# A change to a kernel

A Trainium2 kernel in raw Bass. Each change is traced through the code before it is run; then its result is given, and at the end why.

## The inputs

From the reference program:

~~~python
D_MODEL = 1024
BATCH = 1
SEQ = 1024
DEPTH = 1
GRID_W = 64
CTX_LEN = 256
RET_HEADS = 4
RET_DV = D_MODEL // (2 * RET_HEADS)
RET_DK = RET_DV // 2
HG_HEADS = 4
HG_DV = D_MODEL // (2 * HG_HEADS)
HG_DK = HG_DV
RET_QK_W = RET_HEADS * RET_DK
RET_V_W = RET_HEADS * RET_DV
HG_K_W = HG_HEADS * HG_DK
HG_V_W = HG_HEADS * HG_DV
PROJ_WIDTHS = (RET_QK_W, RET_QK_W, RET_V_W, RET_V_W, HG_K_W, HG_K_W, HG_K_W, HG_V_W, HG_V_W)
PROJ_W = sum(PROJ_WIDTHS)
CHUNK = 64
ROPE_BASE = 10000.0
EPS = 1e-6
N_EXPERTS = 32
TOP_K = 4
D_FF = D_MODEL
SWIGLU_LIMIT = 7.0
SWIGLU_ALPHA = 1.702
MOE_BLOCK = 128
kernel_name = "hybrid_retention_hgrn2_moe_dit"
_drawn_inputs = setup_inputs
def setup_inputs(seed: int = 0) -> dict:
    key = jax.random.key(seed)
    ks = jax.random.split(key, 20)
    f32 = jnp.float32
    sd = D_MODEL ** -0.5
    nrm = lambda k, s: jax.random.normal(k, s, f32)
    return {
        "x": nrm(ks[0], (BATCH, SEQ, D_MODEL)),
        "c": nrm(ks[1], (BATCH, D_MODEL)),
        "ctx": nrm(ks[2], (BATCH, CTX_LEN, D_MODEL)),
        "c_ctx": nrm(ks[3], (D_MODEL,)),
        "w_ada": nrm(ks[4], (DEPTH, D_MODEL, 6 * D_MODEL)) * sd,
        "b_ada": nrm(ks[5], (DEPTH, 6 * D_MODEL)) * 0.02,
        "norm_mix_w": 1.0 + 0.02 * nrm(ks[6], (DEPTH, D_MODEL)),
        "norm_ffn_w": 1.0 + 0.02 * nrm(ks[7], (DEPTH, D_MODEL)),
        "w_in": nrm(ks[8], (DEPTH, D_MODEL, PROJ_W)) * sd,
        "w_out": nrm(ks[9], (DEPTH, D_MODEL, D_MODEL)) * sd,
        "hg_lb": nrm(ks[10], (DEPTH + 1, 2, HG_K_W)) * 0.5,
        "hg_norm_w": 1.0 + 0.02 * nrm(ks[11], (DEPTH, HG_DV)),
        "router_w": nrm(ks[12], (DEPTH, D_MODEL, N_EXPERTS)) * sd,
        "router_b": nrm(ks[13], (DEPTH, N_EXPERTS)) * 0.01,
        "w1": nrm(ks[14], (DEPTH, N_EXPERTS, D_MODEL, 2 * D_FF)) * sd,
        "b1": nrm(ks[15], (DEPTH, N_EXPERTS, 2 * D_FF)) * 0.02,
        "w2": nrm(ks[16], (DEPTH, N_EXPERTS, D_FF, D_MODEL)) * (D_FF ** -0.5),
        "b2": nrm(ks[17], (DEPTH, N_EXPERTS, D_MODEL)) * 0.02,
        "norm_final_w": 1.0 + 0.02 * nrm(ks[18], (D_MODEL,)),
    }
def setup_inputs(seed=0):
    import zlib
    import numpy as np
    out = dict(_drawn_inputs(seed))
    spreads = {}
    factors = {'hg_lb': 2.714,
     'hg_norm_w': 2.982,
     'router_b': 2.855,
     'b1': 6.587,
     'b2': 8.0,
     'norm_final_w': 2.874}
    for name, (base, spread) in spreads.items():
        noise = np.random.default_rng([zlib.crc32(name.encode()), seed]).standard_normal(out[name].shape)
        drawn = base * np.exp(spread * noise) if base else spread * noise
        out[name] = jnp.asarray(drawn.astype(out[name].dtype))
    for name, factor in factors.items():
        out[name] = (out[name] * factor).astype(out[name].dtype)
    return out
~~~

## The kernel

This version passes the check below. Parts that the changes do not touch are left out, as marked.

~~~python
from contextlib import ExitStack
import numpy as np
import concourse.bass as bass
from concourse import mybir
F32 = mybir.dt.float32
F32R = mybir.dt.float32r
U32 = mybir.dt.uint32
I32 = mybir.dt.int32
ALU = mybir.AluOpType
ACT = mybir.ActivationFunctionType
AX = mybir.AxisListType
P = 128
D = 1024
KT = D // P
CTX, SEQ = 256, 1024
CT, LT = CTX // P, SEQ // P
NT = CT + LT
N = CTX + SEQ
HEADS = 4
RDK = 64
HALF = RDK // 2
ADA = 6 * D
NE = 32
TOPK = 4
EPS = 1e-6
CAP = 256
LIMIT = 7.0
PARTS = SEQ // CAP
UNITS = NE + TOPK * SEQ // CAP
SLOTS = 4
WSLOT = 2048
LEVELS = [64, 32, 16, 8, 4, 2, 1]
FINE = LEVELS[2:]
O_RQ, O_RK, O_RV, O_RG, O_HQ, O_ZF, O_ZB, O_HV, O_HG = 0, 256, 512, 1024, 1536, 2048, 2560, 3072, 3584
# ... lines 35 to 59 left out
    out["experts"] = np.tile(np.arange(NE, dtype=f)[None], (P, 1))
    place = np.arange(NE * SEQ)
# ... lines 62 to 66 left out
def alone(engine, passed):
    engine.sem_inc(passed, 1)
class Steps:
    def __init__(self, engine, sem, base=0):
        self.engine, self.sem, self.base, self.n = engine, sem, base, 0
    def did(self, ins):
        self.n += 1
        ins.then_inc(self.sem, 1)
        return self.n
    def wait(self, n=None):
        self.engine.wait_ge(self.sem, self.base + (self.n if n is None else n))
    def link(self, ins):
        self.did(ins)
        self.wait()
# ... lines 81 to 83 left out
    def sb(self, name, shape, dt=F32):
        return self.ctx.enter_context(self.nc.sbuf_tensor(name, shape, dt))
    def sb_twice(self, name, shape):
        at = -(-self.nc.sbuf_base // 32) * 32
        x = self.sb(name, shape)
        return x, self.nc.alloc_sbuf_tensor_at(name + "_r", shape, F32R, offset=at)
    def ps(self, name, shape=(P, 512), dt=F32):
        return self.ctx.enter_context(self.nc.psum_tensor(name, list(shape), dt))
    def sem(self, name):
        self.sems.append(self.ctx.enter_context(self.nc.semaphore(name)))
        return self.sems[-1]
# ... lines 95 to 110 left out
        ms = t.sb("ms", [P, NT])
# ... lines 112 to 115 left out
        ones = t.sb("ones", [P, 1])
# ... lines 117 to 120 left out
        x_in = [t.sem(f"x_in{i}") for i in range(NT)]
# ... lines 122 to 124 left out
        squared = t.sem("squared")
        ms_ready = t.sem("ms_ready")
        root_ready = t.sem("root_ready")
        normed = t.sem("normed")
        turned = t.sem("turned")
# ... lines 130 to 141 left out
        slots, landed, released = keep["slots"], keep["landed"], keep["released"]
        uT, lb, oml = keep["uT"], keep["lb"], keep["oml"]
        ident = keep["ident"]
# ... lines 145 to 263 left out
        mm = pe.matmul(out, uT[:, k, tile * P:(tile + 1) * P], w[:, k, cols], start=(k == 0), stop=(k == KT - 1))
    return mm
def retention(nc, m, dram, keep):
    with ExitStack() as ctx:
# ... lines 268 to 281 left out
        sq = t.sb("r_sq", [P, P])
        ms = t.sb("r_ms", [P, LT])
# ... lines 284 to 288 left out
        tb = [t.ps(f"r_tb{i}") for i in range(2)]
# ... lines 290 to 294 left out
        s_passed = t.sem("r_s_passed")
# ... lines 296 to 301 left out
        turned, qT_ready, kT_ready, qdT_ready = t.sem("r_turned"), t.sem("r_qT_ready"), t.sem("r_kT_ready"), t.sem("r_qdT_ready")
        s_done, st_ready = t.sem("r_s_done"), t.sem("r_st_ready")
        o_done, squared, ms_ready, root_ready, o_ready, o_out = (t.sem("r_" + x) for x in ("o_done", "squared", "ms_ready", "root_ready", "o_ready", "o_out"))
        slots, landed, released = keep["slots"], keep["landed"], keep["released"]
        uT, ident = keep["uT"], keep["ident"]
        w0 = slots[0][:].rearrange("p (k n) -> p k n", k=KT)
        w1 = slots[1][:].rearrange("p (k n) -> p k n", k=KT)
        base = 3 * KT // SLOTS
# ... lines 310 to 417 left out
        def _(v):
            v.wait_ge(trig_in, 32)
            with v.Fori(0, HEADS) as h:
# ... lines 421 to 448 left out
                U = lambda b, i: pu[i // 4][b * RDK:(b + 1) * RDK, (i % 4) * P:(i % 4 + 1) * P]
# ... lines 450 to 471 left out
def hgrn2(nc, m, dram, keep):
    with ExitStack() as ctx:
# ... lines 474 to 496 left out
        sq = t.sb("h_sq", [P, P])
        ms = t.sb("h_ms", [P, LT])
# ... lines 499 to 504 left out
        ps = [t.ps(f"h_ps{i}") for i in range(4)]
        po = t.ps("h_po")
        tb = [t.ps("h_tb"), po]
# ... lines 508 to 510 left out
        S = {x: t.sem("h_" + x) for x in names}
        slots, landed = keep["slots"], keep["landed"]
        uT, ident = keep["uT"], keep["ident"]
        W = [slots[i][:].rearrange("p (k n) -> p k n", k=KT) for i in range(3)]
# ... lines 515 to 517 left out
        RNG = [(0, CTX), (CTX, CTX + 512), (CTX + 512, N)]
# ... lines 519 to 521 left out
        PICKED = [STATES_AT + 2 * (j + 1) for j in range(HT)]
        PICKED += [PICKED[-1] + 3 * NL + 2] + [PICKED[-1] + 3 * NL + 3 + 2 * (j + 1) for j in range(HT - 1)]
        STEPS = PICKED[-1] + 1
# ... lines 525 to 527 left out
        def _(sp):
# ... lines 529 to 531 left out
            with sp.Fori(0, HEADS) as h:
                at = [sp.snap(h * P + x) for x in (O_ZF, O_ZB, O_HQ, O_HV, O_HG)]
# ... lines 534 to 550 left out
        def _(pe):
            with pe.Fori(0, HEADS) as h:
                pe.wait_ge(S["gate_ready"], h * 2)
                pe.wait_ge(landed[0], h * 32 + (L[0] + 32))
                for d in range(2):
                    for j, (a, z) in enumerate(RNG):
# ... lines 557 to 559 left out
                        for k in range(KT):
                            mm = pe.matmul(pj[n % 2][:, 0:z - a], W[0][:, k, d * P:(d + 1) * P], uT[:, k, a:z], start=(k == 0), stop=(k == KT - 1))
                        mm.then_inc(S["z_done"], 1)
                pe.wait_ge(landed[1], h * 32 + (L[1] + 32))
                for j in range(2):
                    pe.wait_ge(S["z_sig"], h * 6 + (5 + j))
                    for k in range(KT):
                        mm = pe.matmul(pj[j][:], W[1][:, k, 0:P], uT[:, k, RNG[j + 1][0]:RNG[j + 1][1]], start=(k == 0), stop=(k == KT - 1))
                    mm.then_inc(S["q_done"], 1)
                for g in range(3):
# ... lines 570 to 573 left out
                    for i in range(min(4, NT - 4 * g)):
                        mm = project(pe, pj[g % 2][:, i * P:(i + 1) * P], uT, 4 * g + i, W[1], slice(P, 2 * P))
                    mm.then_inc(S["v_done"], 1)
                pe.wait_ge(landed[2], h * 16 + (L[2] + 16))
                for g in range(2):
                    pe.wait_ge(S["v_ready"], h * 3 + (g + 2))
                    for i in range(4):
                        mm = project(pe, pj[(g + 1) % 2][:, i * P:(i + 1) * P], uT, CT + 4 * g + i, W[2], slice(0, P))
                    mm.then_inc(S["g_done"], 1)
                for d in range(2):
                    pe.wait_ge(S["dec_ready"], h * 4 + (d + 1))
                    pe.wait_ge(S["o_ready"], h * LT)
                    for g in range(3):
# ... lines 587 to 589 left out
                        for i in range(min(4, NT - 4 * g)):
                            c = 4 * g + i
                            tt = pe.transpose(tb[n % 2][:, i * P:(i + 1) * P], kdec[d][:, c * P:(c + 1) * P], ident[:])
                        tt.then_inc(S["turned"], 1)
                for d in range(2):
                    for g in range(3):
# ... lines 596 to 601 left out
                        for i in range(min(4, NT - 4 * g)):
                            c = 4 * g + i
                            mm = pe.matmul(ps[bank][:, i * P:(i + 1) * P], ktok[d][:, c, :], val[:, c, :], start=True, stop=True)
                        mm.then_inc(S["u_done"], 1)
                pe.wait_ge(S["dve"], h * STEPS + STATES_AT)
                def scores(half, i):
# ... lines 608 to 620 left out
                    for r in range(1, NM):
                        mm = pe.matmul(bank[r // 4][:, (r % 4) * P:(r % 4 + 1) * P], wk[:, r + 1, c], wq[:, r + 1, c], start=True, stop=True)
                    mm.then_inc(S["s_done"], 1)
                def output(j):
# ... lines 625 to 629 left out
                    for d in range(2):
                        mm = pe.matmul(out, qdec[d][:, j * P:(j + 1) * P], state[d][:, j, :], start=False, stop=(d == 1))
# ... lines 632 to 697 left out
        def _(g):
            with g.Fori(0, HEADS) as h:
# ... lines 700 to 702 left out
                g.tensor_tensor(c3(kdec[0]), c3(cum[0])[:, :, P - 1:P].to_broadcast((P, NT, P)), c3(cum[0]), ALU.subtract).then_inc(S["pool_sub"], 1)
                g.wait_ge(S["cumulated"], h * 2 + 2)
                g.tensor_tensor(cum[1][:], cumb[:], cum[1][:], ALU.subtract).then_inc(S["pool_sub"], 1)
                g.wait_ge(S["pool_sub"], h * 3 + 2)
                g.tensor_tensor(c3(qdec[1], 0, SEQ), c3(cumb, CTX)[:, :, P - 1:P].to_broadcast((P, LT, P)), c3(cum[1], CTX), ALU.subtract).then_inc(S["pool_sub"], 1)
                for half in range(2):
                    g.wait_ge(S["s_done"], h * LT + half * HT)
                    for l, hl in enumerate(LEVELS):
# ... lines 711 to 716 left out
                        for out, x, y in ((k4[:, :, 0], mf, fwd[:, :, 0]), (k4[:, :, 1], bwd[:, :, 1], mb),
                                          (q4[:, :, 0], mb, bwd[:, :, 0]), (q4[:, :, 1], fwd[:, :, 1], mf)):
                            g.tensor_tensor(out, x, y, ALU.subtract).then_inc(S["lev_sub"], 1)
        @block.vector
        def _(v):
# ... lines 722 to 726 left out
            v.wait_ge(S["const_in"], 48)
            with v.Fori(0, HEADS) as h:
                c = Steps(v, S["dve"], h * STEPS)
                v.wait_ge(S["logf"], h * 2)
                v.tensor_copy(bnd[:], bound[:, bass.ds(h, 1), :, :].rearrange("p a d n -> p (a d) n")).then_inc(S["bounds"], 1)
# ... lines 732 to 748 left out
                for n, (buf, by) in enumerate([(kdec[0], key[0]), (kdec[1], key[1]), (qdec[0], q), (qdec[1], q)]):
                    v.wait_ge(S["exped"], h * 6 + (n + 1))
# ... lines 751 to 768 left out
                def states():
                    v.wait_ge(S["exped"], h * 6 + 6)
                    v.wait_ge(S["o_done"], h * LT)
                    U = lambda i: ps[i // 4][:, (i % 4) * P:(i % 4 + 1) * P]
# ... lines 773 to 778 left out
                    U = lambda i: ps[(3 + i // 4) % 4][:, (i % 4) * P:(i % 4 + 1) * P]
# ... lines 780 to 783 left out
                def pick(j):
                    v.wait_ge(S["s_done"], h * LT + (j + 1))
                    c.did(v.tensor_tensor(picked[:, 0:4, :], ps[2 * (j % 2)][:].rearrange("p (r n) -> p r n", r=4), masks[:, 0:4, :], ALU.mult))
                    c.link(v.tensor_tensor(picked[:, 4:NM, :], ps[2 * (j % 2) + 1][:, 0:(NM - 4) * P].rearrange("p (r n) -> p r n", n=P), masks[:, 4:NM, :], ALU.mult))
                    if j >= 2:
                        v.wait_ge(S["o_done"], h * LT + (j - 1))
                    v.tensor_reduce(st[j % 2][:], picked[:].rearrange("p r n -> p n r"), AX.X, ALU.add).then_inc(S["st_ready"], 1)
                    v.wait_ge(S["st_ready"], h * LT + (j + 1))
                    assert c.n == PICKED[j], (c.n, j)
                def finish(half):
                    sl = slice(half * HT, half * HT + HT)
                    v.wait_ge(S["squared"], h * LT + (half + 1) * HT)
                    v.tensor_scalar(ms[:, sl], ms[:, sl], 1.0 / P, EPS, ALU.mult, ALU.add).then_inc(S["ms_ready"], 1)
                    v.wait_ge(S["root_ready"], h * 2 + (half + 1))
                    c.link(v.reciprocal(ms[:, sl], ms[:, sl]))
                    for j in range(half * HT, half * HT + HT):
                        v.scalar_tensor_tensor(o[:, j, :], po[:, (j % HT) * P:(j % HT + 1) * P], ms[:, j:j + 1], gate[:, j, :], ALU.mult, ALU.mult).then_inc(S["o_ready"], 1)
                levels(0)
                states()
                assert c.n == STATES_AT, c.n
                for j in range(HT):
                    pick(j)
                levels(1)
                pick(HT)
                finish(0)
                for j in range(HT + 1, LT):
                    pick(j)
                finish(1)
                assert c.n == STEPS, c.n
def route(nc, m, dram, keep):
    with ExitStack() as ctx:
        t = Machine(nc, ctx)
        g1, g2 = t.sb("o_g1", [P, D]), t.sb("o_g2", [P, D])
        scale, shift = t.sb("o_scale", [P, D]), t.sb("o_shift", [P, D])
        fw = t.sb("o_fw", [P, D])
        rw = t.sb("o_rw", [P, KT, NE])
        rb = t.sb("o_rb", [P, NE])
        b2 = t.sb("o_b2", [NE, D])
        earlier = t.sb("o_earlier", [P, P])
        tokens = t.sb("o_tokens", [P, LT])
# ... lines 824 to 874 stand in the diff
            for j in range(4):
                sp.dma_start(W[j], wo[:, :, j * 256:(j + 1) * 256]).then_inc(S["const_in"], 16)
            for n, dst in enumerate((g1, shift, scale, g2)):
                sp.dma_start(dst[:], dram["ada_rows"][:, n * D:(n + 1) * D].to_broadcast((P, D))).then_inc(S["const_in"], 16)
            sp.dma_start(fw[:], dram["norm_ffn_w"].to_broadcast((P, D))).then_inc(S["const_in"], 16)
            sp.dma_start(rw[:], dram["router_w"][0].rearrange("(k p) e -> p k e", p=P)).then_inc(S["const_in"], 16)
            sp.dma_start(rb[:], dram["router_b"].to_broadcast((P, NE))).then_inc(S["const_in"], 16)
            sp.dma_start(b2[:], dram["b2"][0]).then_inc(S["const_in"], 16)
            sp.dma_start(earlier[:], dram["earlier"]).then_inc(S["const_in"], 16)
# ... lines 884 to 1024 stand in the diff
            c.link(v.tensor_copy(cnt[:, 0:1], pl[0:NE, 0:1]))
# ... lines 1026 to 1032 stand in the diff
            for j in range(PARTS):
                c.did(v.tensor_scalar(mine[:, j, :], iota[:, 0:UNITS], more[:, 2, j:j + 1], more[:, 0, j:j + 1], ALU.is_equal, ALU.mult))
            c.wait()
            c.link(v.tensor_reduce(keep["own"][0:NE], mine[:].rearrange("e j u -> e u j"), AX.X, ALU.add))
            c.did(v.tensor_copy(keep["own"][NE:], keep["own"][0:NE]))
            c.did(v.tensor_scalar(units[:, 0, :], keep["own"][0:NE], ids, None, ALU.mult))
            c.did(v.tensor_scalar(units[:, 2, :], iota[:, 0:UNITS], 0.0, n_parts[:], ALU.is_equal, ALU.mult))
            c.did(v.tensor_scalar(units[:, 1, :], mine[:, 0, :], more[:, 1, 0:1], None, ALU.mult))
            c.link(v.tensor_scalar(units[:, 3, :], mine[:, 0, :], begin_all[:, 0:1], None, ALU.mult))
            for j in range(1, PARTS):
                c.did(v.scalar_tensor_tensor(units[:, 1, :], mine[:, j, :], more[:, 1, j:j + 1], units[:, 1, :], ALU.mult, ALU.add))
                c.link(v.scalar_tensor_tensor(units[:, 3, :], mine[:, j, :], begin_all[:, j:j + 1], units[:, 3, :], ALU.mult, ALU.add))
# ... lines 1045 to 1059 stand in the diff
        t = Machine(nc, ctx)
        NB = CAP // P
        PIECES, RING = 12, 4
        KH = KT // 2
        more = [t.sb_twice(f"e_slot{i}", [P, WSLOT]) for i in range(SLOTS, PIECES)]
        raw = keep["slots"] + [x[0] for x in more]
        wlo = keep["slots_r"] + [x[1] for x in more]
        whi = [t.sb(f"e_whi{i}", [P, WSLOT], F32R) for i in range(RING)]
        xhi, xlo = t.sb("e_xhi", [P, KT, CAP], F32R), t.sb("e_xlo", [P, KT, CAP], F32R)
        ahi, alo = t.sb("e_ahi", [P, KT, CAP], F32R), t.sb("e_alo", [P, KT, CAP], F32R)
        xg = [t.sb(f"e_xg{i}", [P, D]) for i in range(NB)]
        yo = t.sb("e_yo", [P, NB, D])
        glu, lin, sig = (t.sb("e_" + n, [P, NB, 256]) for n in ("glu", "lin", "sig"))
        act_rows = [t.sb(f"e_act{i}", [P, NB, 256]) for i in range(2)]
        g2 = t.sb("e_g2", [P, D])
        spark = t.sb("e_spark", [1, 1])
        b1 = t.sb("e_b1", [2 * NE, 2 * D], F32R)
        pick = t.sb("e_pick", [2 * NE, P], F32R)
        lists = t.sb("e_lists", [P, NB, 2])
        idx_next = t.sb("e_idx_next", [P, NB], U32)
        idx_mid, gate_mid = t.sb("e_idx_mid", [P, NB], U32), t.sb("e_gate_mid", [P, NB])
        idx_now = t.sb("e_idx_now", [P, NB], U32)
        hb = [t.ps(f"e_hb{i}", [P, NB, 512]) for i in range(2)]
        yb = [t.ps("e_yb", [P, NB, 512]), hb[1]]
        tb = [t.ps(f"e_tb{i}") for i in range(2)]
        names = """const_in set b1_high b1_ready lists_in mid_ready next_ready now_ready pick_ready gates_ready whi_made wlo_dve wlo_pool
        piece_done glu_ready hid_taken sig_made lin_ready act_ready turned hi_made lo_made y_taken scattered
        g_passed a_passed s_passed""".split()
        S = {n: t.sem("e_" + n) for n in names}
        w_in = [t.sem(f"e_w_in{i}") for i in range(PIECES)]
        gath = [t.sem(f"e_gath{i}") for i in range(NB)]
        ident, U, own = keep["ident"], keep["units"], keep["own"]
        FIRST, GROUPS = 4, 8
        ACT_GROUP, ROW_GROUP = [0, 1, 2, 3], [4, 5, 6, 7]
        ctx.callback(t.clear)
        block = ctx.enter_context(nc.Block())
        def units_of(e):
            return e.snap(e.value_load(U[0:1, 2 * UNITS:2 * UNITS + 1], min_val=1, max_val=UNITS - 1))
        def expert_of(e, u):
# ... lines 1099 to 1108 left out
        def rest(e, i, u, done):
            e.wait_ge(S["whi_made"], u * PIECES + (i + 1))
            e.tensor_tensor(wlo[i % PIECES][:], raw[i % PIECES][:], whi[i % RING][:].bitcast(F32), ALU.subtract).then_inc(done, 1)
        @block.sync
        def _(sp):
            sp.dma_start(g2[:], dram["ada_rows"][:, 3 * D:].to_broadcast((P, D))).then_inc(S["const_in"], 16)
            for i in range(2):
                sp.dma_start(yo[i * NE:(i + 1) * NE].rearrange("p b n -> p (b n)"), dram["b1"][0]).then_inc(S["const_in"], 16)
            def load(i, e):
                w = (dram["w1"] if i < 8 else dram["w2"])[0][bass.ds(e, 1), :, :].rearrange("a (k p) n -> p (a k) n", p=P)[:, i % 2 * KH:(i % 2 + 1) * KH, :]
                to = raw[i][:].rearrange("p (k n) -> p k n", k=KH)
                if i < 8:
                    for f in range(2):
                        col = f * D + i // 2 * 256
                        sp.dma_start(to[:, :, f * 256:(f + 1) * 256], w[:, :, col:col + 256]).then_inc(w_in[i], 16)
                else:
                    col = (i // 2 - 4) * 512
                    sp.dma_start(to, w[:, :, col:col + 512]).then_inc(w_in[i], 32)
# ... lines 1127 to 1140 left out
        def _(g):
            g.wait_ge(S["set"], NB)
            def load_lists(u):
                at = g.value_load(U[0:1, bass.ds(u + 3 * UNITS, 1)], min_val=0, max_val=NE * SEQ - CAP)
                g.dma_start(lists[:], dram["lists"][bass.ds(at, CAP), :].rearrange("(b p) c -> p b c", p=P)).then_inc(S["lists_in"], 16)
# ... lines 1146 to 1156 left out
            with g.Fori(0, n_units) as u:
# ... lines 1158 to 1163 left out
                g.wait_ge(S["turned"], u * GROUPS + FIRST)
# ... lines 1165 to 1170 left out
                g.wait_ge(S["scattered"], u * (16 * NB))
# ... lines 1172 to 1174 left out
                def scatter(nb):
                    for b in range(nb):
                        n = 1 if b < nb - 1 else 1 + NB - nb
                        g.indirect_dma_start(dram["sum"], bass.IndirectOffsetOnAxis(ap=idx_now[:, b:b + 1], axis=0), yo[:, b, :], None,
                                             compute_op=ALU.add).then_inc(S["scattered"], 16 * n)
# ... lines 1180 to 1191 left out
        def _(pe):
            n_units = units_of(pe)
            def turn_rows(g, base, loads):
# ... lines 1195 to 1202 left out
                for k in range(4):
                    tt = pe.transpose(tb[g % 2][:, k * P:(k + 1) * P], xg[b][:, (4 * hf + k) * P:(4 * hf + k + 1) * P], ident[:])
# ... lines 1205 to 1208 left out
            with pe.Fori(0, n_units) as u:
                cnt = count_of(pe, u)
                base = u * GROUPS + FIRST
                def turn_act(p, nb):
# ... lines 1213 to 1215 left out
                    for b in range(nb):
                        for q in range(2):
                            tt = pe.transpose(tb[g % 2][:, (2 * b + q) * P:(2 * b + q + 1) * P], act_rows[p % 2][:, b, q * P:(q + 1) * P], ident[:])
                    tt.then_inc(S["turned"], 1)
                def products(out, hi, lo, nb, i):
                    wait_rest(pe, i, u)
                    wh, wl = whi[i % RING][:], wlo[i][:]
                    for b in range(nb):
                        c = slice(b * P, (b + 1) * P)
                        for k in range(KH):
# ... lines 1226 to 1228 left out
                            mm = pe.matmul(out[:, b, :], lo[:, kk, c], wh[:, w], start=False, stop=(kk == KT - 1))
# ... lines 1230 to 1261 left out
        def _(act):
# ... lines 1263 to 1278 left out
            with act.Fori(0, n_units) as u:
                cnt = count_of(act, u)
                base = u * GROUPS + FIRST
# ... lines 1282 to 1309 left out
        def _(v):
# ... lines 1311 to 1319 left out
            def low_rows(r, parity, count):
                v.wait_ge(S["hi_made"], count)
                b, hf = r // 2, r % 2
                to = (slice(None), slice(4 * hf, 4 * hf + 4), slice(b * P, (b + 1) * P))
# ... lines 1324 to 1331 left out
            with v.Fori(0, n_units) as u:
                cnt = count_of(v, u)
                base = u * GROUPS + FIRST
# ... lines 1335 to 1339 left out
                def low_act(p, nb):
                    g = ACT_GROUP[p]
                    v.wait_ge(S["hi_made"], base + (g + 1))
                    to = lambda x: x[:, 2 * p:2 * p + 2, 0:nb * P].rearrange("p q (b n) -> p b q n", b=nb)
# ... lines 1344 to 1393 left out
def finish(nc, m, dram, keep):
    with ExitStack() as ctx:
        t = Machine(nc, ctx)
        x = t.sb("f_x", [P, LT, D])
        sq = t.sb("f_sq", [P, D])
        nw = t.sb("f_nw", [P, D])
        ms = t.sb("f_ms", [P, LT])
        w_in, squared, ms_ready, root_ready, inv_ready, ready, out = (t.sem("f_" + n) for n in ("w_in", "squared", "ms_ready", "root_ready", "inv_ready", "ready", "out"))
        x_in = [t.sem(f"f_x_in{i}") for i in range(LT)]
# ... lines 1403 to 1438 left out
def build(nc, dram, stages=99):
# ... lines 1440 to 1442 left out
        dram["v_rows"] = nc.dram_tensor("v_rows", [SEQ, D], F32, kind="Internal").ap()
        dram["sum"] = nc.dram_tensor("sum", [SEQ + CAP, D], F32, kind="Internal").ap()
        dram["lists"] = nc.dram_tensor("lists", [NE * SEQ, 2], F32, kind="Internal").ap()
        dram["merged"] = nc.dram_tensor("merged", [SEQ, D], F32, kind="Internal").ap()
        slots = [m.sb_twice(f"slot{i}", [P, WSLOT]) for i in range(SLOTS)]
        keep = dict(
            slots=[x[0] for x in slots], slots_r=[x[1] for x in slots],
            landed=[m.sem(f"landed{i}") for i in range(SLOTS)], released=[m.sem(f"released{i}") for i in range(SLOTS)],
            ident=m.sb("ident", [P, P]), const_in=m.sem("const_in"),
            lb=m.sb("lb", [P, 8]), oml=m.sb("oml", [P, 8]), lb_ready=m.sem("lb_ready"), emptied=m.sem("emptied"), bound_part=m.sem("bound_part"), u_ready=m.sem("u_ready"),
        )
# ... lines 1454 to 1471 left out
    arrays, dram = {}, {}
# ... lines 1473 to 1481 left out
~~~

## The check

Each version is built for the chip and then run in the instruction-level simulator with its race detector on. The run must end, and the outputs must be finite and agree with the reference within bounds. A version can fail by a data race, a semaphore race, a deadlock, NaN or inf, wrong values, a read of memory that it has not written, or a refusal by the build. The simulator fills memory that was never written with NaN and refuses most reads of bytes that still belong to an earlier tile. The race detector takes semaphore waits and drains, with what follows from them, as order. Queue order serves between TensorE's matmuls and transposes, except in the row-tile case below; on another engine it does not order a compute instruction's write after an earlier compute instruction's read, whatever the distance. It also counts as data races, when nothing orders them, two engines on one PSUM bank and 32-partition quadrant, reads included; two matmuls from different row tiles of one tiling mode into one bank and quadrant; and two Pool instructions in which different Q7 cores both read or both write the same 16 partitions, the cores being counted from each operand's start partition. A wait on an engine's compute instruction covers its earlier compute instructions. Most reads of SBUF or PSUM bytes last written under another tensor's name are refused, padding included.

## Change 1, to the kernel above

~~~diff
--- before.py
+++ after.py
@@ -824,51 +824,50 @@
         experts = t.sb("o_experts", [P, NE])
         base = t.sb("o_base", [P, NE])
         ones = t.sb("o_ones", [P, P])
-        mt = t.sb("o_mt", [P, D])
-        x = t.sb("o_x", [P, D])
-        mT = t.sb("o_mT", [P, KT, P])
-        h_ = t.sb("o_h", [P, D])
+        mt = [t.sb(f"o_mt{j}", [P, D]) for j in range(2)]
+        x = [t.sb(f"o_x{j}", [P, D]) for j in range(2)]
+        mT = [t.sb(f"o_mT{j}", [P, KT, P]) for j in range(2)]
+        h_ = t.sb("o_h", [P, LT, D])
         sq = t.sb("o_sq", [P, D])
-        ms = t.sb("o_ms", [P, 1])
-        vv = t.sb("o_v", [P, D])
+        ms = [t.sb(f"o_ms{j}", [P, 1]) for j in range(2)]
+        vv = [t.sb(f"o_v{j}", [P, D]) for j in range(2)]
         vT = t.sb("o_vT", [P, KT, P])
-        out = t.sb("o_out", [P, D])
         n_parts = t.sb("o_n_parts", [NE, 1])
-        lg = t.sb("o_lg", [P, NE])
-        top = t.sb("o_top", [P, 8])
-        topi = t.sb("o_topi", [P, 8], U32)
-        topf = t.sb("o_topf", [P, TOPK])
-        nmax = t.sb("o_nmax", [P, 1])
-        ex = t.sb("o_ex", [P, TOPK])
-        den = t.sb("o_den", [P, 1])
-        pairs = t.sb("o_pairs", [P, TOPK, 2])
-        hot = t.sb("o_hot", [P, TOPK, NE])
-        pick = t.sb("o_pick", [P, TOPK, NE])
-        sel = t.sb("o_sel", [P, NE])
-        seen = t.sb("o_seen", [P, NE])
-        dense = t.sb("o_dense", [P, NE])
-        denseT = t.sb("o_denseT", [NE, P])
-        place = t.sb("o_place", [P, NE])
-        dest = t.sb("o_dest", [P, TOPK])
-        desti = t.sb("o_desti", [P, TOPK], U32)
+        lg = t.sb("o_lg", [P, LT, NE])
+        top = t.sb("o_top", [P, LT, 8])
+        topi = t.sb("o_topi", [P, LT, 8], U32)
+        topf = t.sb("o_topf", [P, LT * TOPK])
+        ex = t.sb("o_ex", [P, LT, TOPK])
+        den = t.sb("o_den", [P, LT])
+        pairs = t.sb("o_pairs", [P, LT, TOPK, 2])
+        hot = t.sb("o_hot", [P, LT * TOPK, NE])
+        pick = t.sb("o_pick", [P, LT * TOPK, NE])
+        sel = t.sb("o_sel", [P, LT, NE])
+        seen = t.sb("o_seen", [P, LT + 1, NE])
+        dense = t.sb("o_dense", [P, LT, NE])
+        denseT = t.sb("o_denseT", [NE, LT, P])
+        place = t.sb("o_place", [P, LT, NE])
+        dest = t.sb("o_dest", [P, LT * TOPK])
+        desti = t.sb("o_desti", [P, LT * TOPK], U32)
         cnt = t.sb("o_cnt", [NE, 2])
         more = t.sb("o_more", [NE, 3, PARTS])
         units = t.sb("o_units", [NE, 4, UNITS])
         mine = t.sb("o_mine", [NE, PARTS, UNITS])
         iota = t.sb("o_iota", [NE, UNITS + 1 + 2 * PARTS])
         tb = [t.ps(f"o_tb{i}") for i in range(2)]
-        py = [t.ps(f"o_py{i}") for i in range(2)]
-        pl, pp, pd = t.ps("o_pl"), t.ps("o_pp"), t.ps("o_pd")
-        names = """const_in dve merged_in x_in turned mT_ready y_done h_ready squared ms_ready root_ready v_ready v_out
+        py = [t.ps(f"o_py{j}", [P, 2, 512]) for j in range(2)]
+        pl, pp = t.ps("o_pl"), t.ps("o_pp")
+        names = """const_in dve turned mT_ready y_done h_ready squared ms_ready root_ready v_ready
         vT_ready logits_done lg_ready top_ready exped sel_ready placed_done dense_ready denseT_done denseT_ready bias_done out_ready
-        sum_out dest_ready scattered seen_ready counted unit_step units_done v_passed g_passed s_passed""".split()
+        sum_out dest_ready scattered seen_ready counted unit_step units_done v_passed s_passed""".split()
         S = {n: t.sem("o_" + n) for n in names}
-        slots, landed, ident = keep["slots"], keep["landed"], keep["ident"]
-        W = [slots[i][:].rearrange("p (k n) -> p k n", k=KT) for i in range(4)]
+        merged_in, x_in, v_out = ([t.sem(f"o_{n}{j}") for j in range(2)] for n in ("merged_in", "x_in", "v_out"))
+        ident = keep["ident"]
+        W = [keep["slots"][i][:].rearrange("p (k n) -> p k n", k=KT) for i in range(4)]
         ctx.callback(t.clear)
         block = ctx.enter_context(nc.Block())
-        NCONST = 12
-        STEPS = 21
+        NCONST = 16
+        STEPS = 2 * 3
         @block.sync
         def _(sp):
             wo = dram["w_out"][0].rearrange("(k p) n -> p k n", p=P)
@@ -884,141 +883,170 @@
             sp.dma_start(tokens[:], dram["tokens"]).then_inc(S["const_in"], 16)
             sp.dma_start(experts[:], dram["experts"]).then_inc(S["const_in"], 16)
             sp.dma_start(iota[:], dram["unit_ids"]).then_inc(S["const_in"], 16)
-            with sp.Fori(0, LT) as i:
-                at = sp.snap(i * P)
-                sp.wait_ge(S["turned"], i * 4)
-                alone(sp, S["s_passed"])
-                sp.dma_start(mt[:], dram["merged"][bass.ds(at, P), :]).then_inc(S["merged_in"], 16)
-                sp.wait_ge(S["h_ready"], i)
-                alone(sp, S["s_passed"])
-                sp.dma_start(x[:], dram["x"][0][bass.ds(at, P), :]).then_inc(S["x_in"], 16)
-                sp.wait_ge(S["v_ready"], i + 1)
-                alone(sp, S["s_passed"])
-                sp.dma_start(dram["v_rows"][bass.ds(at, P), :], vv[:]).then_inc(S["v_out"], 16)
+            with sp.Fori(0, LT // 2) as t_:
+                at = [sp.snap(t_ * (2 * P) + j * P) for j in range(2)]
+                for j in range(2):
+                    sp.wait_ge(S["turned"], t_ * 8)
+                    alone(sp, S["s_passed"])
+                    sp.wait_ge(S["h_ready"], t_ * 2)
+                    alone(sp, S["s_passed"])
+                    sp.dma_start(mt[j][:], dram["merged"][bass.ds(at[j], P), :]).then_inc(merged_in[j], 16)
+                    sp.dma_start(x[j][:], dram["x"][0][bass.ds(at[j], P), :]).then_inc(x_in[j], 16)
+                for j in range(2):
+                    sp.wait_ge(S["v_ready"], t_ * 2 + (j + 1))
+                    alone(sp, S["s_passed"])
+                    sp.dma_start(dram["v_rows"][bass.ds(at[j], P), :], vv[j][:]).then_inc(v_out[j], 16)
+            for i in range(LT):
                 sp.wait_ge(S["out_ready"], i + 1)
-                alone(sp, S["s_passed"])
-                sp.dma_start(dram["sum"][bass.ds(at, P), :], out[:]).then_inc(S["sum_out"], 16)
-            sp.wait_ge(S["v_out"], 16 * LT)
+                sp.dma_start(dram["sum"][i * P:(i + 1) * P, :], h_[:, i, :]).then_inc(S["sum_out"], 16)
+            for j in range(2):
+                sp.wait_ge(v_out[j], 8 * LT)
             sp.wait_ge(S["sum_out"], 16 * LT)
         @block.tensor
         def _(pe):
-            pe.wait_ge(S["const_in"], 16 * (NCONST + 4))
-            with pe.Fori(0, LT) as i:
+            pe.wait_ge(S["const_in"], 16 * NCONST)
+            with pe.Fori(0, LT // 2) as t_:
+                for j in range(2):
+                    pe.wait_ge(merged_in[j], t_ * 16 + 16)
+                    for n in range(2):
+                        if j:
+                            pe.wait_ge(S["mT_ready"], t_ * 4 + (n + 1))
+                        else:
+                            pe.wait_ge(S["vT_ready"], t_ * 4)
+                        for k in range(4):
+                            tt = pe.transpose(tb[n][:, k * P:(k + 1) * P], mt[j][:, (4 * n + k) * P:(4 * n + k + 1) * P], ident[:])
+                        tt.then_inc(S["turned"], 1)
+                    pe.wait_ge(S["mT_ready"], t_ * 4 + (2 * j + 2))
+                    pe.wait_ge(S["h_ready"], t_ * 2)
+                    for c in range(4):
+                        for k in range(KT):
+                            mm = pe.matmul(py[j][:, c // 2, (c % 2) * 256:(c % 2 + 1) * 256], mT[j][:, k, :], W[c][:, k, :], start=(k == 0), stop=(k == KT - 1))
+                    mm.then_inc(S["y_done"], 1)
+                for j in range(2):
+                    pe.wait_ge(S["v_ready"], t_ * 2 + (j + 1))
+                    for n in range(2):
+                        if j:
+                            pe.wait_ge(S["vT_ready"], t_ * 4 + (n + 1))
+                        for k in range(4):
+                            tt = pe.transpose(tb[n][:, k * P:(k + 1) * P], vv[j][:, (4 * n + k) * P:(4 * n + k + 1) * P], ident[:])
+                        tt.then_inc(S["turned"], 1)
+                    pe.wait_ge(S["vT_ready"], t_ * 4 + (2 * j + 2))
+                    pe.wait_ge(S["lg_ready"], t_ * 2 + j)
+                    for k in range(KT):
+                        mm = pe.matmul(pl[:, 0:NE], vT[:, k, :], rw[:, k, :], start=(k == 0), stop=(k == KT - 1))
+                    mm.then_inc(S["logits_done"], 1)
+            pe.wait_ge(S["sel_ready"], 1)
+            pe.wait_ge(S["seen_ready"], 1 + LT)
+            pe.matmul(pp[:, 0:LT * NE], earlier[:], sel[:].rearrange("p i e -> p (i e)"), start=True, stop=False)
+            pe.matmul(pp[:, 0:LT * NE], ones[:], seen[:, 0:LT, :].rearrange("p i e -> p (i e)"), start=False, stop=True).then_inc(S["placed_done"], 1)
+            pe.wait_ge(S["dense_ready"], 1)
+            for i in range(LT):
+                tt = pe.transpose(tb[i // 4][0:NE, (i % 4) * P:(i % 4 + 1) * P], dense[:, i, :], ident[:])
+            tt.then_inc(S["denseT_done"], 1)
+            pe.wait_ge(S["denseT_ready"], 2)
+            for i in range(LT):
+                if i >= 2:
+                    pe.wait_ge(S["out_ready"], i - 1)
                 for n in range(2):
-                    if n == 0:
-                        pe.wait_ge(S["merged_in"], i * 16 + 16)
-                        pe.wait_ge(S["vT_ready"], i * 2)
-                    for k in range(4):
-                        tt = pe.transpose(tb[n][:, k * P:(k + 1) * P], mt[:, (4 * n + k) * P:(4 * n + k + 1) * P], ident[:])
-                    tt.then_inc(S["turned"], 1)
-                pe.wait_ge(S["mT_ready"], i * 2 + 2)
-                pe.wait_ge(S["out_ready"], i)
-                for j in range(4):
-                    for k in range(KT):
-                        mm = pe.matmul(py[j // 2][:, (j % 2) * 256:(j % 2 + 1) * 256], mT[:, k, :], W[j][:, k, :], start=(k == 0), stop=(k == KT - 1))
-                mm.then_inc(S["y_done"], 1)
-                pe.wait_ge(S["v_ready"], i + 1)
-                for n in range(2):
-                    for k in range(4):
-                        tt = pe.transpose(tb[n][:, k * P:(k + 1) * P], vv[:, (4 * n + k) * P:(4 * n + k + 1) * P], ident[:])
-                    tt.then_inc(S["turned"], 1)
-                pe.wait_ge(S["vT_ready"], i * 2 + 2)
-                for k in range(KT):
-                    mm = pe.matmul(pl[:, 0:NE], vT[:, k, :], rw[:, k, :], start=(k == 0), stop=(k == KT - 1))
-                mm.then_inc(S["logits_done"], 1)
-                pe.wait_ge(S["sel_ready"], i + 1)
-                pe.matmul(pp[:, 0:NE], earlier[:], sel[:], start=True, stop=False)
-                pe.matmul(pp[:, 0:NE], ones[:], seen[:], start=False, stop=True).then_inc(S["placed_done"], 1)
-                pe.wait_ge(S["dense_ready"], i + 1)
-                pe.transpose(pd[0:NE, 0:P], dense[:], ident[:]).then_inc(S["denseT_done"], 1)
-                pe.wait_ge(S["denseT_ready"], i + 1)
-                for n in range(2):
-                    mm = pe.matmul(py[n][:], denseT[:], b2[:, n * 512:(n + 1) * 512], start=True, stop=True)
+                    mm = pe.matmul(py[i % 2][:, n, :], denseT[:, i, :], b2[:, n * 512:(n + 1) * 512], start=True, stop=True)
                 mm.then_inc(S["bias_done"], 1)
-            pe.wait_ge(S["seen_ready"], LT + 1)
-            pe.matmul(pl[0:NE, 0:1], seen[:], ones[:, 0:1], start=True, stop=True).then_inc(S["counted"], 1)
+            pe.matmul(pl[0:NE, 0:1], seen[:, LT, :], ones[:, 0:1], start=True, stop=True).then_inc(S["counted"], 1)
+            pe.wait_ge(S["unit_step"], 1)
+            pe.matmul(pl[0:NE, 0:1], earlier[0:NE, 0:NE], n_parts[:], start=True, stop=True).then_inc(S["counted"], 1)
             pe.wait_ge(S["unit_step"], 2)
-            pe.matmul(pl[0:NE, 0:1], earlier[0:NE, 0:NE], n_parts[:], start=True, stop=True).then_inc(S["counted"], 1)
-            pe.wait_ge(S["unit_step"], 3)
             pe.matmul(pl[0:1, 0:4 * UNITS], ones[0:NE, 0:1], units[:].rearrange("e a u -> e (a u)"), start=True, stop=True).then_inc(S["counted"], 1)
         @block.scalar
         def _(act):
-            with act.Fori(0, LT) as i:
-                for n in range(2):
-                    act.wait_ge(S["turned"], i * 4 + (n + 1))
-                    act.activation(mT[:, 4 * n:4 * n + 4, :], tb[n][:].rearrange("p (k n) -> p k n", k=4), ACT.Copy).then_inc(S["mT_ready"], 1)
-                act.wait_ge(S["h_ready"], i + 1)
-                act.activation(sq[:], h_[:], ACT.Square, accum_out=ms[:]).then_inc(S["squared"], 1)
-                act.wait_ge(S["ms_ready"], i + 1)
-                act.activation(ms[:], ms[:], ACT.Sqrt).then_inc(S["root_ready"], 1)
-                for n in range(2):
-                    act.wait_ge(S["turned"], i * 4 + (n + 3))
-                    act.activation(vT[:, 4 * n:4 * n + 4, :], tb[n][:].rearrange("p (k n) -> p k n", k=4), ACT.Copy).then_inc(S["vT_ready"], 1)
-                act.wait_ge(S["top_ready"], i + 1)
-                act.activation(ex[:], top[:, 0:TOPK], ACT.Exp, bias=nmax[:], accum_out=den[:]).then_inc(S["exped"], 1)
-                act.wait_ge(S["denseT_done"], i + 1)
-                act.activation(denseT[:], pd[0:NE, 0:P], ACT.Copy).then_inc(S["denseT_ready"], 1)
+            with act.Fori(0, LT // 2) as t_:
+                def root(j):
+                    act.wait_ge(S["h_ready"], t_ * 2 + (j + 1))
+                    act.wait_ge(S["squared"], t_ * 2 + j)
+                    act.activation(sq[:], h_[:, bass.ds(t_ * 2 + j, 1), :].rearrange("p a n -> p (a n)"), ACT.Square, accum_out=ms[j][:]).then_inc(S["squared"], 1)
+                    act.wait_ge(S["ms_ready"], t_ * 2 + (j + 1))
+                    act.activation(ms[j][:], ms[j][:], ACT.Sqrt).then_inc(S["root_ready"], 1)
+                def turned(j, what, to, ready):
+                    for n in range(2):
+                        act.wait_ge(S["turned"], t_ * 8 + (4 * what + 2 * j + n + 1))
+                        if what:
+                            act.wait_ge(S["logits_done"], t_ * 2 + j)
+                        act.activation(to[:, 4 * n:4 * n + 4, :], tb[n][:].rearrange("p (k n) -> p k n", k=4), ACT.Copy).then_inc(S[ready], 1)
+                turned(0, 0, mT[0], "mT_ready")
+                turned(1, 0, mT[1], "mT_ready")
+                root(0)
+                root(1)
+                turned(0, 1, vT, "vT_ready")
+                turned(1, 1, vT, "vT_ready")
+            act.wait_ge(S["top_ready"], 1)
+            act.activation(ex[:], ex[:], ACT.Exp).then_inc(S["exped"], 1)
+            act.wait_ge(S["denseT_done"], 1)
+            for n in range(2):
+                act.activation(denseT[:, 4 * n:4 * n + 4, :], tb[n][0:NE, :].rearrange("p (i n) -> p i n", i=4), ACT.Copy).then_inc(S["denseT_ready"], 1)
         @block.vector
         def _(v):
-            v.memset(ones[:], 1.0).then_inc(S["seen_ready"], 1)
-            v.memset(seen[:], 0.0).then_inc(S["unit_step"], 1)
-            v.wait_ge(S["const_in"], 16 * (NCONST + 4))
+            v.memset(ones[:], 1.0).then_inc(S["units_done"], 1)
+            v.memset(seen[:, 0, :], 0.0).then_inc(S["seen_ready"], 1)
+            v.wait_ge(S["const_in"], 16 * NCONST)
             c = Steps(v, S["dve"])
             c.did(v.tensor_scalar(base[:], experts[:], float(SEQ), None, ALU.mult))
             c.link(v.scalar_tensor_tensor(scale[:], scale[:], 1.0, fw[:], ALU.add, ALU.mult))
-            with v.Fori(0, LT) as i:
-                c = Steps(v, S["dve"], i * STEPS + 2)
-                v.wait_ge(S["y_done"], i + 1)
-                v.wait_ge(S["x_in"], i * 16 + 16)
-                for n in range(2):
-                    c.did(v.tensor_tensor(h_[:, n * 512:(n + 1) * 512], py[n][:], g1[:, n * 512:(n + 1) * 512], ALU.mult))
-                c.wait()
-                v.tensor_tensor(h_[:], h_[:], x[:], ALU.add).then_inc(S["h_ready"], 1)
-                v.wait_ge(S["squared"], i + 1)
-                v.tensor_scalar(ms[:], ms[:], 1.0 / D, EPS, ALU.mult, ALU.add).then_inc(S["ms_ready"], 1)
-                v.wait_ge(S["root_ready"], i + 1)
-                c.link(v.reciprocal(ms[:], ms[:]))
-                v.wait_ge(S["v_out"], i * 16)
-                c.link(v.scalar_tensor_tensor(vv[:], h_[:], ms[:], scale[:], ALU.mult, ALU.mult))
-                v.tensor_tensor(vv[:], vv[:], shift[:], ALU.add).then_inc(S["v_ready"], 1)
-                v.wait_ge(S["logits_done"], i + 1)
-                c.did(v.tensor_tensor(lg[:], pl[:, 0:NE], rb[:], ALU.add))
-                c.wait()
-                alone(v, S["v_passed"])
-                c.did(v.max(out=top[:], in_=lg[:]))
-                c.wait()
-                alone(v, S["v_passed"])
-                c.did(v.max_index(out=topi[:], in_max=top[:], in_values=lg[:]))
-                v.tensor_scalar(nmax[:], top[:, 0:1], -1.0, None, ALU.mult).then_inc(S["top_ready"], 1)
-                c.wait()
-                c.link(v.tensor_copy(topf[:], topi[:, 0:TOPK]))
-                for k in range(TOPK):
-                    c.did(v.tensor_scalar(hot[:, k, :], experts[:], topf[:, k:k + 1], None, ALU.is_equal))
-                c.wait()
-                v.tensor_reduce(sel[:], hot[:].rearrange("p k e -> p e k"), AX.X, ALU.add).then_inc(S["sel_ready"], 1)
-                v.wait_ge(S["exped"], i + 1)
-                v.wait_ge(S["scattered"], i * 64)
-                c.link(v.reciprocal(den[:], den[:]))
-                c.did(v.tensor_copy(pairs[:, :, 0], tokens[:, bass.ds(i, 1)].to_broadcast((P, TOPK))))
-                c.link(v.tensor_scalar(pairs[:, :, 1], ex[:], den[:], None, ALU.mult))
-                c.link(v.tensor_tensor(pick[:], hot[:], pairs[:, :, 1:2].to_broadcast((P, TOPK, NE)), ALU.mult))
-                v.tensor_reduce(dense[:], pick[:].rearrange("p k e -> p e k"), AX.X, ALU.add).then_inc(S["dense_ready"], 1)
-                v.wait_ge(S["placed_done"], i + 1)
-                v.wait_ge(S["dense_ready"], i + 1)
+            with v.Fori(0, LT // 2) as t_:
+                c = Steps(v, S["dve"], t_ * STEPS + 2)
+                for j in range(2):
+                    h = h_[:, bass.ds(t_ * 2 + j, 1), :].rearrange("p a n -> p (a n)")
+                    v.wait_ge(S["y_done"], t_ * 2 + (j + 1))
+                    v.wait_ge(x_in[j], t_ * 16 + 16)
+                    c.link(v.tensor_tensor(h, py[j][:].rearrange("p a n -> p (a n)"), g1[:], ALU.mult))
+                    v.tensor_tensor(h, h, x[j][:], ALU.add).then_inc(S["h_ready"], 1)
+                    v.wait_ge(S["squared"], t_ * 2 + (j + 1))
+                    v.tensor_scalar(ms[j][:], ms[j][:], 1.0 / D, EPS, ALU.mult, ALU.add).then_inc(S["ms_ready"], 1)
+                    v.wait_ge(S["root_ready"], t_ * 2 + (j + 1))
+                    c.link(v.reciprocal(ms[j][:], ms[j][:]))
+                    v.wait_ge(v_out[j], t_ * 16)
+                    v.wait_ge(S["turned"], t_ * 8)
+                    c.link(v.scalar_tensor_tensor(vv[j][:], h, ms[j][:], scale[:], ALU.mult, ALU.mult))
+                    v.tensor_tensor(vv[j][:], vv[j][:], shift[:], ALU.add).then_inc(S["v_ready"], 1)
+                for j in range(2):
+                    v.wait_ge(S["logits_done"], t_ * 2 + (j + 1))
+                    v.tensor_tensor(lg[:, bass.ds(t_ * 2 + j, 1), :].rearrange("p a e -> p (a e)"), pl[:, 0:NE], rb[:], ALU.add).then_inc(S["lg_ready"], 1)
+                assert c.n == STEPS, c.n
+            c = Steps(v, S["dve"], LT // 2 * STEPS + 2)
+            v.wait_ge(S["lg_ready"], LT)
+            for i in range(LT):
+                c.did(v.max(out=top[:, i, :], in_=lg[:, i, :]))
+            c.wait()
+            for i in range(LT):
+                c.did(v.max_index(out=topi[:, i, :], in_max=top[:, i, :], in_values=lg[:, i, :]))
+            v.tensor_tensor(ex[:], top[:, :, 0:TOPK], top[:, :, 0:1].to_broadcast((P, LT, TOPK)), ALU.subtract).then_inc(S["top_ready"], 1)
+            c.wait()
+            c.link(v.tensor_copy(topf[:].rearrange("p (i k) -> p i k", k=TOPK), topi[:, :, 0:TOPK]))
+            shape = (P, LT * TOPK, NE)
+            by_tile = lambda a: a.rearrange("p (i k) e -> p i e k", k=TOPK)
+            c.link(v.tensor_tensor(hot[:], experts[:].unsqueeze(1).to_broadcast(shape), topf[:].unsqueeze(2).to_broadcast(shape), ALU.is_equal))
+            v.tensor_reduce(sel[:], by_tile(hot[:]), AX.X, ALU.add).then_inc(S["sel_ready"], 1)
+            v.wait_ge(S["sel_ready"], 1)
+            for i in range(LT):
                 v.wait_ge(S["seen_ready"], i + 1)
-                v.tensor_tensor(seen[:], seen[:], sel[:], ALU.add).then_inc(S["seen_ready"], 1)
-                c.link(v.tensor_tensor(place[:], pp[:, 0:NE], base[:], ALU.add))
-                c.link(v.tensor_tensor(pick[:], hot[:], place[:].unsqueeze(1).to_broadcast((P, TOPK, NE)), ALU.mult))
-                c.link(v.tensor_reduce(dest[:], pick[:], AX.X, ALU.add))
-                v.tensor_copy(desti[:], dest[:]).then_inc(S["dest_ready"], 1)
+                v.tensor_tensor(seen[:, i + 1, :], seen[:, i, :], sel[:, i, :], ALU.add).then_inc(S["seen_ready"], 1)
+            v.wait_ge(S["exped"], 1)
+            c.link(v.tensor_reduce(den[:], ex[:], AX.X, ALU.add))
+            c.link(v.reciprocal(den[:], den[:]))
+            c.did(v.tensor_copy(pairs[:, :, :, 0], tokens[:].unsqueeze(2).to_broadcast((P, LT, TOPK))))
+            c.link(v.tensor_tensor(ex[:], ex[:], den[:].unsqueeze(2).to_broadcast((P, LT, TOPK)), ALU.mult))
+            gates = ex[:].rearrange("p i k -> p (i k)")
+            c.did(v.tensor_copy(pairs[:, :, :, 1], ex[:]))
+            c.link(v.tensor_tensor(pick[:], hot[:], gates.unsqueeze(2).to_broadcast(shape), ALU.mult))
+            v.tensor_reduce(dense[:], by_tile(pick[:]), AX.X, ALU.add).then_inc(S["dense_ready"], 1)
+            v.wait_ge(S["placed_done"], 1)
+            v.wait_ge(S["dense_ready"], 1)
+            c.link(v.tensor_tensor(place[:], pp[:, 0:LT * NE].rearrange("p (i e) -> p i e", i=LT), base[:].unsqueeze(1).to_broadcast((P, LT, NE)), ALU.add))
+            c.link(v.tensor_tensor(pick[:].rearrange("p (i k) e -> p i k e", k=TOPK), hot[:].rearrange("p (i k) e -> p i k e", k=TOPK),
+                                   place[:].unsqueeze(2).to_broadcast((P, LT, TOPK, NE)), ALU.mult))
+            c.link(v.tensor_reduce(dest[:], pick[:], AX.X, ALU.add))
+            v.tensor_copy(desti[:], dest[:]).then_inc(S["dest_ready"], 1)
+            for i in range(LT):
                 v.wait_ge(S["bias_done"], i + 1)
-                v.wait_ge(S["sum_out"], i * 16)
-                for n in range(2):
-                    c.did(v.tensor_tensor(out[:, n * 512:(n + 1) * 512], py[n][:], g2[:, n * 512:(n + 1) * 512], ALU.mult))
-                c.wait()
-                v.tensor_tensor(out[:], out[:], h_[:], ALU.add).then_inc(S["out_ready"], 1)
-                assert c.n == STEPS, c.n
-            c = Steps(v, S["dve"], LT * STEPS + 2)
+                c.link(v.tensor_tensor(mt[i % 2][:], py[i % 2][:].rearrange("p a n -> p (a n)"), g2[:], ALU.mult))
+                v.tensor_tensor(h_[:, i, :], h_[:, i, :], mt[i % 2][:], ALU.add).then_inc(S["out_ready"], 1)
             ids = iota[:, UNITS:UNITS + 1]
             begin, begin_all = iota[:, UNITS + 1:UNITS + 1 + PARTS], iota[:, UNITS + 1 + PARTS:]
             v.wait_ge(S["counted"], 1)
@@ -1026,7 +1054,7 @@
             c.link(v.tensor_tensor(more[:, 1, :], cnt[:, 0:1].to_broadcast((NE, PARTS)), begin, ALU.subtract))
             c.link(v.tensor_scalar(more[:, 0, :], more[:, 1, :], 0.0, None, ALU.is_gt))
             v.tensor_reduce(n_parts[:], more[:, 0, :], AX.X, ALU.add).then_inc(S["unit_step"], 1)
-            v.wait_ge(S["unit_step"], 2)
+            v.wait_ge(S["unit_step"], 1)
             v.wait_ge(S["counted"], 2)
             c.link(v.tensor_copy(cnt[:, 1:2], pl[0:NE, 0:1]))
             c.link(v.tensor_tensor(more[:, 2, :], cnt[:, 1:2].to_broadcast((NE, PARTS)), iota[:, 0:PARTS], ALU.add))
@@ -1045,15 +1073,14 @@
             v.sem_inc(S["unit_step"], 1)
             v.wait_ge(S["counted"], 3)
             v.tensor_copy(keep["units"][:], pl[0:1, 0:4 * UNITS]).then_inc(S["units_done"], 1)
-            v.wait_ge(S["units_done"], 1)
+            v.wait_ge(S["units_done"], 2)
         @block.gpsimd
         def _(g):
             g.wait_ge(keep["emptied"], 32)
-            with g.Fori(0, LT) as i:
-                g.wait_ge(S["dest_ready"], i + 1)
-                alone(g, S["g_passed"])
-                for k in range(TOPK):
-                    g.indirect_dma_start(dram["lists"], bass.IndirectOffsetOnAxis(ap=desti[:, k:k + 1], axis=0), pairs[:, k, :], None).then_inc(S["scattered"], 16)
+            g.wait_ge(S["dest_ready"], 1)
+            for n in range(LT * TOPK):
+                g.indirect_dma_start(dram["lists"], bass.IndirectOffsetOnAxis(ap=desti[:, n:n + 1], axis=0),
+                                     pairs[:, n // TOPK, n % TOPK, :], None).then_inc(S["scattered"], 16)
             g.wait_ge(S["scattered"], 16 * TOPK * LT)
 def experts(nc, m, dram, keep):
     with ExitStack() as ctx:
~~~

### Trace

1. Hunks in order.
 - Allocations: `mt`, `x`, `mT`, `ms`, `vv` become pairs. `h_` becomes [P, 8, 1024], and the router tensors gain a tile dimension. `out`, `nmax` and bank `pd` go. `py` becomes two tensors of two banks. `merged_in`, `x_in`, `v_out` become pairs. NCONST is 16 and STEPS is 6.
 - Sync: four trips of two tiles; `sum` is stored after the loop.
 - Tensor: paired projections and logits; placement, dense transposes and bias follow the loop.
 - Scalar: `root` and `turned` helpers, then one Exp and two denseT copies.
 - Vector: paired norm loop; routing for all tiles at once; an output loop.
 - Unit counting: `unit_step` and `units_done` are renumbered.
 - Pool: 32 scatters after one wait.

2. Space. PSUM is tb 2 + py 4 + pl 1 + pp 1 = 8 banks, exactly full. SBUF has 32 KiB of slots, 20 of row constants, 32 of `h_`, 32 of mt/x/mT/vv pairs, 8 of sq and vT, 8 of hot and pick, 4 of b2, and small tensors. That is near 152 KiB, well under the roughly 208 usable.

3. Constants. The sync DMAs are 4 `W[j]`, 4 rows, then fw, rw, rb, b2, earlier, tokens, experts and iota: 16. `16 * NCONST` = 256 fits what was 12 + 4.

4. PE and ACT on tb. Each trip gives `turned` 8, `mT_ready` 4 and `vT_ready` 4.
 - t=0, j=0: waits are 0, and transposes go to tb[0], tb[1] (`turned` 1, 2).
 - j=1: `pe.wait_ge(S["mT_ready"], t_ * 4 + (n + 1))` waits 1 then 2, so ACT has left each bank first.
 - Before the vv transposes, PE has waited `mT_ready` 4 for py[1]. For j=1 it waits `vT_ready` 1 and 2.
 - t=1 begins with `vT_ready` 4; t=3 with 12.
 ACT waits `8t+1..4` for mT and `8t+5..8` for vT, matching PE's order. No bank is shared at once.

5. Is mT or vT overwritten under a matmul? ACT's write to mT[0] at t=1 waits `turned` 9, which covers PE's earlier matmuls; the Trainium skill states that matmuls start and complete in program order. vT has its own guard: `act.wait_ge(S["logits_done"], t_ * 2 + j)`, so the second tile's write waits for the first's logits.

6. py and pl. PE waits `h_ready` 2t before py[0] and py[1]. Each h add follows the linked read of py, so both old reads are over. For pl, `pe.wait_ge(S["lg_ready"], t_ * 2 + j)` gives 0, 1, 2 up to 7, each after the previous add read pl.

7. Loads and stores. mt and x reload at trip t after `turned` 8t and `h_ready` 2t: all of the previous trip. vv[j] is rewritten after `v_out[j]` 16t and `turned` 8t, covering the store and the transposes. Each paired DMA semaphore has one DMA in flight between its waits. The end waits 8*8 = 64 = 4 trips of 16.

8. Could the trip's engines wait in a ring? PE gives y_done 1 and 2 without v_ready. DVE gives h_ready 1 and waits `squared` 1. ACT reaches `root(0)` after the four mT copies, which need only PE. It then does Square and Sqrt; DVE gives v_ready 1, repeats for j=1, and reaches logits. ACT's `root(1)` precedes vT, and PE's vv transposes need only v_ready. The trip completes, and t=1 repeats with offsets.

9. sq and ms. `act.wait_ge(S["squared"], t_ * 2 + j)` orders sq's rewrite. ms[j] is rewritten at t+1 after `h_ready` 2t+3+j, whose DVE add comes after the old vv instruction that read ms[j].

10. DVE counts. Per j there are three links: h product, reciprocal, vv. Two give 6 = STEPS. After four trips the base is 26, agreeing with `LT // 2 * STEPS + 2`.

11. Max. `v.wait_ge(S["lg_ready"], LT)` covers all eight logits rows. `max`, then `c.wait()`, then `max_index` orders top. The `alone(v, ...)` calls go. In the printed old code they separate waits inside a `Fori` from max or DMA instructions, and these waits are constants outside any loop. Nothing printed shows constants need one, though the Trainium skill does not say; this remains a risk of refusal.

12. Router vectors. `hot` is linked before sel and pick; sel is waited before seen. seen[:, 0] gets its memset (`seen_ready` 1) and slices 1 to 8 are written in turn, so PE's `1 + LT` = 9 is exact. It also covers the `ones` memset, earlier on DVE. ex passes DVE, ACT, DVE through `top_ready` and `exped`. pick's second write follows `v.wait_ge(S["dense_ready"], 1)`, after the reduction that read it.

13. Operand rules. The place product has three free dimensions (i, k, e), with k at step 0 for place, fitting the three-dimensional pattern the Trainium skill names for tensor_tensor. py's 1024 columns cross two banks; multi-bank reads by one instruction are stated as allowed. Each instruction has at most one PSUM input.

14. Placement values. pp[:, 0:256] gets earlier against sel (rank within the tile), then ones against seen[:, 0:8] (earlier tiles), one group. Adding base, masking with hot and summing over e reproduces the per-tile destinations. Softmax subtracts the maximum first and sums all four exponentials: the same result.

15. Bias loop. tb is free: PE waited `vT_ready` 16 in the last trip. One `denseT_done` follows all eight transposes; ACT's two copies give `denseT_ready` 2. Is mt[i % 2] overwritten at i=2 while the add of i=0 reads it, on DVE alone? `bias_done` 3 follows PE's wait on `out_ready` 1 at i=2, which is that add. At i=7, `bias_done` 8 implies `out_ready` 6, the add of tile 5. The same wait frees py. The old PE reads of mt are covered by `bias_done` 1.

16. Tail. `counted` 1 uses seen[:, LT], the total; pl is past its last logits read, since seen_ready 9 is later on DVE. `unit_step` is now 1 for n_parts and 2 for units, as PE waits. `units_done` is 1 from ones and 2 from the copy, as waited. Stores of h_[:, i] follow `out_ready` i+1.

17. Pool. desti column n = 4i + k matches `pairs[:, n // TOPK, n % TOPK, :]`. `dest_ready` covers both pairs copies, earlier on DVE. 32 * 16 = 512 equals the final wait, and destinations are distinct. Nothing rewrites pairs, so the dropped `scattered` wait has nothing to guard.

18. Weighing: no fault found. The riskiest new access is the reuse of mt[i % 2] in the output loop, closed by `pe.wait_ge(S["out_ready"], i - 1)` through `bias_done`. The remaining doubts are the builder's treatment of the bare waits before max and of the new access patterns. The forecast is a pass.

Verdict before the run: it passes the check (chance of passing: 80 in 100).

### Result

The version passed the check.

## Why change 1 passed

A near version failed with a data race:

~~~text
RaceCondition: Single-core race (core 0)
READ(o_denseT) without proper synchronization with prior op WRITE(o_denseT) which is Activation instruction #424, but this READ is only synchronized with Activation instructions through #423.
Prior Instruction I-2964 : ACT Activation out=[dt.float32@o_denseT_set+512:[[1024, 32], [1, 512]]] in=[dt.float32@o_tb1_set:[[512, 32], [1, 512]], 0, 1, 0] func=ActivationFunctionType.Copy  update:S[o_denseT_ready]++1
[cut]
~~~

From that version to this one:

~~~diff
--- before.py
+++ after.py
@@ -944,5 +944,5 @@
                 tt = pe.transpose(tb[i // 4][0:NE, (i % 4) * P:(i % 4 + 1) * P], dense[:, i, :], ident[:])
             tt.then_inc(S["denseT_done"], 1)
-            pe.wait_ge(S["denseT_ready"], 1)
+            pe.wait_ge(S["denseT_ready"], 2)
             for i in range(LT):
                 if i >= 2:
~~~

The tightest place is the new split of `denseT`. ACT fills it with two copies, each incrementing `denseT_ready`: n=0 writes tiles 0 to 3 from `tb[0]`, n=1 writes tiles 4 to 7 from `tb[1]`. PE then loops over eight tiles, two bias matmuls each, reading `denseT[:, i, :]`. `pe.wait_ge(S["denseT_ready"], 2)` puts both copies before the first of them.

The near version waits for 1, and only that line differs. Its message names the second copy: `o_denseT_set+512`, which is 4 tiles of 128 elements, read from `o_tb1_set`, instruction #424, while the read is ordered only through #423. The reading instruction is cut from the message; likely it is the bias matmul at i=4, the first to use the second half. The later waits `pe.wait_ge(S["out_ready"], i - 1)` do not help: DVE's output loop waits on `bias_done`, not on ACT's second copy, so nothing passes that order on.

The rule is in the message and the stated check: a semaphore wait on an engine's compute instructions orders a read after those whose increments it covers and the compute instructions before them on that engine, but not, by itself, after a later one such as the second copy here. The Trainium skill agrees that engines run in parallel and meet only through semaphores. The old kernel had one copy and one increment per tile, waited as `i + 1`.

On a chip. No chip run of this version is shown, and a pass in the simulator leaves that open.

The trace in hindsight. The forecast was right. Step 15 decided it: two copies give `denseT_ready` 2, and the printed wait asks for 2. That step neither quotes the wait nor says that each copy fills four tiles, so the point where the near version breaks is only touched; the closing step named the reuse of `mt[i % 2]` instead. Recounted, `out_ready` i - 1 closes that reuse: 1 at i=2, 6 at i=7. One clause of step 8 is false: for j=1 PE's vv transposes need not only v_ready but also `vT_ready` at `t_ * 4 + (n + 1)`, as step 4 says; ACT's copies for j=0 give those counts, so no ring follows. Step 11 rested on a guess about the removed `alone` calls, and step 13 on reading the skill's three-dimensional pattern as three free dimensions; the pass settles that build and simulator accept both here.

To carry over. When one tile's copy and increment are batched into several copies that each increment a semaphore, check that the consumer's wait equals the count of the last copy it reads, and that no later wait is relied on unless it passes that order on.
